# A change to a kernel

A Trainium2 kernel in raw Bass. Each change is traced through the code before it is run; then its result is given, and at the end why.

## The inputs

From the reference program:

~~~python
D_MODEL = 1024
BATCH = 1
SEQ = 256
DEPTH = 2
RET_HEADS = 8
RET_DK = 64
RET_DV = D_MODEL // RET_HEADS
RET_CHUNK = 128
RET_ROPE_BASE = 10000.0
ATT_HD = 64
ATT_HEADS = D_MODEL // ATT_HD
ATT_KV_HEADS = 4
WINDOW = 128
ATT_BLOCK = 128
ROPE_DIMS = ATT_HD // 4
ROPE_THETA = 500000.0
PEER_HEADS = 8
PEER_NKEYS = 128
PEER_EXPERTS = PEER_NKEYS * PEER_NKEYS
PEER_QDIM = 256
PEER_TOPK = 16
PEER_CHUNK = 128
EPS = 1e-6
NEG_INF = -1e30
kernel_name = "hybrid_retention_swa_peer_adaln"
_drawn_inputs = setup_inputs
def setup_inputs(seed: int = 0) -> dict:
    key = jax.random.key(seed)
    ks = jax.random.split(key, 18)
    D = D_MODEL
    in_w = 2 * RET_HEADS * RET_DK + 2 * RET_HEADS * RET_DV + ATT_HEADS * ATT_HD + 2 * ATT_KV_HEADS * ATT_HD + 2 * D
    nrm = jax.random.normal
    x = nrm(ks[0], (BATCH, SEQ, D), jnp.float32)
    c = nrm(ks[1], (BATCH, D), jnp.float32)
    positions = (jnp.arange(SEQ, dtype=jnp.int32)[None, :]
                 + jax.random.randint(ks[2], (BATCH, 1), 0, 1024, dtype=jnp.int32))
    ada_w = nrm(ks[3], (DEPTH, D, 6 * D), jnp.float32) * (0.2 * D ** -0.5)
    ada_b = nrm(ks[4], (DEPTH, 6 * D), jnp.float32) * 0.1
    norm1_g = 1.0 + 0.05 * nrm(ks[5], (DEPTH, D), jnp.float32)
    norm2_g = 1.0 + 0.05 * nrm(ks[6], (DEPTH, D), jnp.float32)
    w_in = nrm(ks[7], (DEPTH, D, in_w), jnp.float32) * D ** -0.5
    ret_gn_g = 1.0 + 0.05 * nrm(ks[8], (DEPTH, RET_HEADS * RET_DV), jnp.float32)
    sinks = 0.5 * nrm(ks[9], (DEPTH, ATT_HEADS), jnp.float32)
    w_out = nrm(ks[10], (DEPTH, D, D), jnp.float32) * D ** -0.5
    peer_wq = nrm(ks[11], (DEPTH, D, PEER_HEADS * PEER_QDIM), jnp.float32) * D ** -0.5
    peer_k1 = nrm(ks[12], (DEPTH, PEER_HEADS, PEER_NKEYS, PEER_QDIM // 2), jnp.float32) * (PEER_QDIM // 2) ** -0.5
    peer_k2 = nrm(ks[13], (DEPTH, PEER_HEADS, PEER_NKEYS, PEER_QDIM // 2), jnp.float32) * (PEER_QDIM // 2) ** -0.5
    peer_u = nrm(ks[14], (DEPTH, PEER_EXPERTS, D), jnp.float32) * D ** -0.5
    peer_v = nrm(ks[15], (DEPTH, PEER_EXPERTS, D), jnp.float32) * PEER_HEADS ** -0.5
    final_g = 1.0 + 0.05 * nrm(ks[16], (D,), jnp.float32)
    return {"x": x, "c": c, "positions": positions, "ada_w": ada_w, "ada_b": ada_b,
            "norm1_g": norm1_g, "norm2_g": norm2_g, "w_in": w_in, "ret_gn_g": ret_gn_g,
            "sinks": sinks, "w_out": w_out, "peer_wq": peer_wq, "peer_k1": peer_k1,
            "peer_k2": peer_k2, "peer_u": peer_u, "peer_v": peer_v, "final_g": final_g}
def setup_inputs(seed=0):
    import zlib
    import numpy as np
    out = dict(_drawn_inputs(seed))
    spreads = {}
    factors = {'norm1_g': 5.647, 'norm2_g': 5.557, 'ret_gn_g': 8.0, 'sinks': 32.762}
    for name, (base, spread) in spreads.items():
        noise = np.random.default_rng([zlib.crc32(name.encode()), seed]).standard_normal(out[name].shape)
        drawn = base * np.exp(spread * noise) if base else spread * noise
        out[name] = __import__('jax').numpy.asarray(drawn.astype(out[name].dtype))
    for name, factor in factors.items():
        out[name] = (out[name] * factor).astype(out[name].dtype)
    return out
~~~

## The kernel

This version passes the check below. Parts that the changes do not touch are left out, as marked.

~~~python
from contextlib import ExitStack
import concourse.bass as bass
import concourse.mybir as mybir
import numpy as np
F32 = mybir.dt.float32
F32R = mybir.dt.float32r
F16 = mybir.dt.float16
I32 = mybir.dt.int32
U32 = mybir.dt.uint32
ALU = mybir.AluOpType
ACT = mybir.ActivationFunctionType
AX_X = mybir.AxisListType.X
ds = bass.ds
P = 128
D = 1024
SEQ = 256
DEPTH = 2
EPS = 1e-6
KC = D // P
TB = SEQ // P
RH, RDK, RDV = 8, 64, 128
AH, AKV, AHD = 16, 4, 64
# ... lines 23 to 28 left out
C_RQ, C_RK, C_RV, C_AQ, C_AK, C_AV, C_GB, C_GA, C_RG = 0, 4, 8, 16, 24, 26, 28, 36, 44
V_HALF = 512
N_WIN = 52
N_ROT = 9
GA_RAW = 41
N_WOUT, N_WQ, N_U, N_V = KC, 2 * PH, NKEYS, NKEYS
# ... lines 35 to 43 left out
RING = 4
LONG = 16
N_MOD = 6 * KC
SH1, SC1, G1, SH2, SC2, G2 = range(0, N_MOD, KC)
# ... lines 48 to 54 stand in the diff
SWAPS = 4
BATCH = 8
N_GATE = SEQ // BATCH
POOL_TOK, ACT_TOK = 3, 4
GATE_SCALE = 1024.0
W_PJ = 0
W_DS = W_PJ + N_WIN * SEQ
DW = SEQ + P
W_PT0 = W_DS
W_HF = W_DS + RH * DW
W_SQ = W_HF + KC * SEQ
W_JUNK = W_SQ
W_ROT = W_SQ + 1024
W_DECAY = W_SQ + KC * SEQ
W_S0 = W_DECAY
W_PT1 = W_DECAY
W_TRIG = W_DECAY + RH * DW
W_MASK = W_TRIG + 4 * SEQ
W_VTOK = W_MASK + 2 * P
VW = D + AKV * AHD
W_S1 = W_VTOK + TB * VW
# ... lines 76 to 94 left out
def unit_at(i):
    pair, half, one = i // 4, i // 2 % 2, i % 2
    return PH * half + 2 * pair + one, 2 * pair + half
def gate_after(b):
    return G_FIRST + b * 50 // N_GATE
K_ID, K_ONE, K_IOTA = 0, 128, 256
K_FR, K_FA, K_EPS = 384, 385, 386
K_ALL = 388
# ... lines 103 to 109 stand in the diff
MAGIC = 12582912.0
PI_SAFE = 3.1415925
def ge(eng, sem, value):
    if isinstance(value, int) and value <= 0:
        return
    eng.wait_ge(sem, value)
class Steps:
    def __init__(self, eng, sem):
        self.eng, self.sem, self.n, self.shift = eng, sem, 0, 0
    def done(self, ins):
        ins.then_inc(self.sem, 1)
        self.n += 1
        return self.n + self.shift
    def wait(self, value=None):
        self.eng.wait_ge(self.sem, self.n + self.shift if value is None else value)
    def link(self, ins):
        self.done(ins)
        self.wait()
    def loop(self, count, per, body, first=0):
# ... lines 129 to 134 left out
def build(nc, x, c, positions, consts, decay, mask, vectors, ada, win, wout, wq, keys, u, v, out):
    ctx = ExitStack()
    with ctx:
        def sb(name, shape, dt=F32):
            return ctx.enter_context(nc.sbuf_tensor(name, shape, dt))
        def sem(name):
            return ctx.enter_context(nc.semaphore(name))
# ... lines 142 to 150 left out
        cond = sb("cond", [P, D])
        hot1 = sb("hot1", [P, 2, BATCH, NKEYS])
        hot2 = sb("hot2", [P, 2, BATCH, NKEYS])
        mod_ring1 = hot2[:].rearrange("p s b n -> p s (b n)")
        con = sb("con", [P, K_ALL])
        vec = sb("vec", [P, V_ALL])
        mod = sb("mod", [P, DEPTH, N_MOD])
        alpha = sb("alpha", [P, KC])
        rt = sb("rt", [P, 3, SEQ])
        mod_sum = sb("mod_sum", [P, 2 * MOD_GROUP])
        small = sb("small", [P, 2, 4, AH])
        moment = sb("moment", [P, 4, TB * RH])
        acted = sb("acted", [P, 2, SEQ])
# ... lines 164 to 169 stand in the diff
        eps = con[:, K_EPS:K_EPS + 1]
        def words(at, *shape):
            n = int(np.prod(shape))
            ap = big[:, at:at + n]
            if len(shape) == 1:
                return ap
            names = " ".join("abcd"[:len(shape)])
            return ap.rearrange(f"p ({names}) -> p {names}", **dict(zip("abcd", shape)))
        pj = words(W_PJ, N_WIN, SEQ)
        sq = words(W_SQ, KC, SEQ)
        hf = words(W_HF, KC, SEQ)
        decay_t = words(W_DECAY, RH, DW)
# ... lines 182 to 190 left out
        mod_first = words(W_PJ, MOD_FIRST, D)
        qt = words(W_QT, 2 * PH, SEQ)
        kt = words(W_KT, 2 * PH, NKEYS)
        score = words(W_SCORE, UNITS, 2 * NKEYS)
# ... lines 195 to 197 left out
        hot1h = hot1[:].rearrange("p s b n -> p (s b n)").bitcast(F16)[:, 0:2 * BATCH * NKEYS].rearrange(
            "p (s b n) -> p s b n", s=2, b=BATCH)
        hot2h = hot2[:].rearrange("p s b n -> p (s b n)").bitcast(F16).rearrange(
            "p (s b n c) -> p s b c n", s=2, b=BATCH, c=2)
        gate16 = rt[:, 2, :].bitcast(F16).rearrange("p (t c) -> p c t", c=2)
        acts = words(0, NKEYS, SEQ)
# ... lines 204 to 209 stand in the diff
        act_step, vec_step, unit_step = map(sem, ("act_step", "vec_step", "unit_step"))
# ... lines 211 to 216 stand in the diff
        keys_in = sem("keys_in")
        x_ready, sq_ready, ssq_ready, root_ready, scaled_x, hhi_ready, h_ready = map(sem, (
            "x_ready", "sq_ready", "ssq_ready", "root_ready", "scaled_x", "hhi_ready", "h_ready"))
        swap_in = [sem(f"swap_in{s}") for s in range(2)]
        sin_done, rotated, v_copied = map(sem, ("sin_done", "rotated", "v_copied"))
        ret_scored, ret_decayed, ret_out, ret_copied = map(sem, ("ret_scored", "ret_decayed", "ret_out", "ret_copied"))
        gn_mean, gn_sq, gn_std, gn_normed, gn_turned, gn_scaled, gates_in = map(sem, (
            "gn_mean", "gn_sq", "gn_std", "gn_normed", "gn_turned", "gn_scaled", "gates_in"))
        att_taken, mix_done = map(sem, ("att_taken", "mix_done"))
        att_scored, att_max, att_exp, att_prob, att_turned, att_copied, att_out = map(sem, (
            "att_scored", "att_max", "att_exp", "att_prob", "att_turned", "att_copied", "att_out"))
        att_masked = sem("att_masked")
        merged, mhi_ready, mlo_ready = map(sem, ("merged", "mhi_ready", "mlo_ready"))
        score_ready, score_copied = map(sem, ("score_ready", "score_copied"))
        shifted, exped, gates_ready, choice_turned, choices_ready = map(sem, (
            "shifted", "exped", "gates_ready", "choice_turned", "choices_ready"))
        hot1_ready, hot2_pool, hot2_act, hot2_dve, gate_mat, gate_used = map(sem, (
            "hot1_ready", "hot2_pool", "hot2_act", "hot2_dve", "gate_mat", "gate_used"))
        ones_ready, score_used, producted = map(sem, ("ones_ready", "score_used", "producted"))
        phi_ready, plo_ready = map(sem, ("phi_ready", "plo_ready"))
        y_done, y_copied, y_turned = map(sem, ("y_done", "y_copied", "y_turned"))
        result, stored = map(sem, ("result", "stored"))
        EV = E_ALL
        bank = lambda b: ps[:, b, :]
# ... lines 241 to 243 left out
        def _(sp):
            def load(src, i, j, base, l):
                n = base + RING * i + j
                ge(sp, lo_ready, n - RING + 1)
                sp.dma_start(raw[:, j, :], src(l, RING * i + j)).then_inc(raw_in[j], 16)
            ada_all = ada.rearrange("l n p d -> (l n) p d")
            def mod_load(n, s, used):
                ge(sp, mod_used, used)
                sp.dma_start(mod_ring1[:, s, :], ada_all[n]).then_inc(mod_in1[s], 16)
            def swap(l, g):
                c, half = (2 * g, RDK // 2) if g < 4 else (C_AQ + 2 * (g - 4), AHD // 8)
                ge(sp, rotated, N_ROT * l + g - 1)
                sp.wait_ge(out_taken, l * EV + evicted(c + 1) + 1)
# ... lines 257 to 277 stand in the diff
                base = l * N_BLOCKS
                for q, (count, src) in enumerate(srcs):
                    first = 0
                    def mods_behind(n):
                        for k in range(2, MOD_WIN):
                            if l == 0 and n == min(MOD_AT[k - 2] + 5, B_WQ - 1):
                                mod_load(MOD_FIRST + k, k % 2, MOD_FIRST + k - 1)
                    if q == 0:
                        if l:
                            for j in range(RING):
                                load(src, 0, j, base, l)
                            sp.wait_ge(block_done, l * N_BLOCKS)
                            sp.wait_ge(trig_out, 16)
                            sp.dma_start(words(W_TRIG, 4 * SEQ), trig_dram).then_inc(trig_in, 16)
                        sp.dma_start(words(W_DECAY, RH * DW), decay).then_inc(tables_in, 16)
                        sp.dma_start(mask_t, mask).then_inc(tables_in, 16)
# ... lines 294 to 299 stand in the diff
                        first = N_WIN // RING
                    if q == 1:
                        for k in range(N_WOUT):
                            load(src, k // RING, k % RING, base, l)
                            mods_behind(B_WOUT + k)
                        first = N_WOUT // RING
                    if q == 4 and l + 1 < DEPTH:
                        def both(i):
                            for j in range(RING):
                                load(src, i, j, base, l)
# ... lines 310 to 313 left out
                        sp.wait_ge(gate_used, (l + 1) * N_GATE)
# ... lines 315 to 319 left out
                        first = n_both
# ... lines 321 to 324 left out
                    if q == 1:
                        sp.wait_ge(att_out, TB * (l + 1))
                        sp.dma_start(words(W_KT, 2 * PH * NKEYS), keys[l]).then_inc(keys_in, 16)
                    base += count
            for k in range(0, KC, 2):
                sp.wait_ge(result, k + 2)
                sp.dma_start(out[:, k:k + 2, :], hf[:, k:k + 2, :]).then_inc(stored, 16)
            sp.wait_ge(stored, 16 * (KC // 2))
        @block.gpsimd
        def _(pool):
            for l in range(DEPTH):
                pool.wait_ge(choices_ready, 2 * (l + 1))
                pool.wait_ge(gates_ready, l + 1)
                def hot(i, first=False):
                    for s in range(2):
# ... lines 340 to 342 left out
                        for t in range(POOL_TOK):
                            col = ds(b * BATCH + t, 1)
                            last = nc.gpsimd.tensor_scalar(hot2[:, s, t, :], iota, rt[:, 1, col], rt[:, 2, col],
                                                           ALU.is_equal, ALU.mult)
# ... lines 347 to 350 left out
        def _(act):
            st = Steps(act, act_step)
            def round_hi(n, j):
                act.wait_ge(raw_in[j], (n - j) * (16 // RING) + 16)
                ge(act, block_done, n - 1)
                nc.scalar.copy(w_hi[:, j % 2, :], raw[:, j, :]).then_inc(hi_ready, 1)
            def take(n, dst, func, j):
# ... lines 358 to 367 stand in the diff
                if q == 0:
                    root_table()
                for k in range(KC):
# ... lines 371 to 377 stand in the diff
            def root(q):
                act.wait_ge(ssq_ready, q + 1)
                nc.scalar.activation(rs[:, 0, :], bank(E[1])[:, 0:SEQ], ACT.Abs_reciprocal_sqrt, bias=eps,
                                     scale=1.0 / D).then_inc(root_ready, 1)
# ... lines 382 to 389 stand in the diff
                                         ).then_inc(hhi_ready, 1)
            for l in range(DEPTH):
                norm(2 * l, SH1, l * N_BLOCKS)
                def copy_v(f):
                    act.wait_ge(block_done, l * N_BLOCKS + C_RV + 4 * (f + 1))
                    for t in range(TB):
                        nc.scalar.copy(vtok[:, t, V_HALF * f:V_HALF * (f + 1)], bank((E, M)[f][t])).then_inc(v_copied, 1)
                def copy_av():
                    act.wait_ge(block_done, l * N_BLOCKS + C_GB)
                    nc.scalar.copy(vtok[:, :, D:VW], bank(M[1]).rearrange("p (t n) -> p t n", t=TB)).then_inc(v_copied, 1)
# ... lines 400 to 430 left out
                def copy_p(b, g):
                    act.wait_ge(att_turned, 12 * l + 4 * b + g + 1)
                    if b == 0:
                        o = p_t[0][:, 4 * g:4 * g + 4, 0, :]
                        i_ = bank(M[g % 2]).rearrange("p (h n) -> p h n", h=4)
                    else:
                        o = p_t[1][:, 2 * g:2 * g + 2, :, :]
                        i_ = bank(M[g % 2]).rearrange("p (h k n) -> p h k n", h=2, k=2)
                    nc.scalar.copy(o, i_).then_inc(att_copied, 1)
                def merged_hi(g):
                    act.wait_ge(merged, 4 * l + g + 1)
                    o = h_hi[:, 2 * g:2 * g + 2, :] if g else p_hi[:]
                    nc.scalar.copy(o, hf[:, 2 * g:2 * g + 2, :]).then_inc(mhi_ready, 1)
                for m in range(N_WIN):
                    n = l * N_BLOCKS + m
                    round_hi(n + 2, (m + 2) % RING)
# ... lines 447 to 452 stand in the diff
                        copy_av()
                    if m in (14, 16, 18, 20):
                        copy_ret((m - 14) // 2)
# ... lines 456 to 462 left out
                    if 33 <= m < 37:
                        exps(0, m - 33)
                    if 35 <= m < 39:
# ... lines 466 to 471 stand in the diff
                    if m in (41, 42):
                        gb = pj[:, C_GB + 4 * (m - 41):C_GB + 4 * (m - 40), :]
                        nc.scalar.activation(gb, gb, ACT.Sigmoid).then_inc(gates_in, 1)
                    if m == 43:
                        ga = pj[:, C_GA:GA_RAW, :]
                        nc.scalar.activation(ga, ga, ACT.Sigmoid).then_inc(gates_in, 1)
# ... lines 478 to 487 left out
                def copy_scores(pair):
                    for g in (2 * pair, 2 * pair + 1):
                        act.wait_ge(score_ready, 8 * l + g + 1)
                        unit = PH * (g % 2) + 2 * pair
                        nc.scalar.copy(score[:, unit:unit + 2, :],
                                       bank(M[g % 2]).rearrange("p (a n) -> p a n", a=2)).then_inc(score_copied, 1)
# ... lines 494 to 499 left out
                def fill(g):
                    lo, hi = M_PROD + 4 * g, min(M_PROD + 4 * g + 4, N_U)
                    nc.scalar.copy(acts[:, lo:hi, :].rearrange("p m (h t) -> p (m h) t", h=2),
                                   ones.unsqueeze(1).broadcast_to([P, 2 * (hi - lo), P])).then_inc(ones_ready, 1)
                def hot(b):
                    if b >= 2:
                        act.wait_ge(gate_mat, l * N_GATE + b - 1)
                    for t in range(ACT_TOK):
                        o = hot2[:, b % 2, POOL_TOK + t, :]
                        col = b * BATCH + POOL_TOK + t
                        nc.scalar.activation(o, iota, ACT.Square, bias=rt[:, 1, col:col + 1], scale=-1.0).then_inc(act_step, 1)
                        st.n += 1
                    st.wait()
# ... lines 513 to 524 left out
                for m in range(N_U):
# ... lines 526 to 543 left out
                    nc.scalar.activation(o, bank(E[m % 2])[:, 0:SEQ], ACT.Gelu).then_inc(out_taken, 1)
# ... lines 545 to 578 left out
        def _(dve):
            st = Steps(dve, vec_step)
            us = Steps(dve, unit_step)
            tt, ts, stt = nc.vector.tensor_tensor, nc.vector.tensor_scalar, nc.vector.scalar_tensor_tensor
            def low(n, j):
                dve.wait_ge(hi_ready, n + 1)
                tt(w_lo[:, j % 2, :], raw[:, j, :], w_hi[:, j % 2, :].bitcast(F32), ALU.subtract).then_inc(lo_ready, 1)
            mod_all = mod[:].rearrange("p l n -> p (l n)")
            def mod_block(s, uses):
                dve.wait_ge(mod_in1[s], uses)
                row = mod_ring1[:, s, :]
                nc.vector.tensor_tensor_reduce(row, row, cond[:], 1.0, 0.0, ALU.mult, ALU.add,
                                               mod_sum[:, s:s + 1]).then_inc(mod_used, 1)
# ... lines 592 to 615 stand in the diff
                ssq = bank(E[1])[:, 0:SEQ]
                dve.wait_ge(root_ready, q + 1)
                st.link(tt(ysq, y0, y0, ALU.mult))
                st.link(stt(ysq, ssq, D * EPS, ysq, ALU.add, ALU.mult))
                st.link(stt(rstd, ysq, -3.0 * D, y0, ALU.add, ALU.mult))
            def gains(l, gain, sc, lo, hi):
                st.link(stt(alpha[:, lo:hi], mod[:, l, sc + lo:sc + hi], 1.0, vec[:, gain + lo:gain + hi], ALU.add, ALU.mult))
                st.link(ts(alpha[:, lo:hi], alpha[:, lo:hi], RSTD_FACTOR, None, ALU.mult))
            def scale(k):
                return stt(hf[:, k, :], xT[:, k, :], alpha[:, k:k + 1], rstd, ALU.mult, ALU.mult)
            def h_low(q, sh, k):
# ... lines 627 to 656 stand in the diff
                        h_low(q, sh, k - 1)
                    if k == LOW_AT:
                        low(n + 1, (n + 1) % RING)
                h_low(q, sh, KC - 1)
            st.link(nc.vector.tensor_copy(iota16[:], iota))
            for l in range(DEPTH):
# ... lines 663 to 670 stand in the diff
                    cosb = trig[:, a:a + 1, :].broadcast_to([P, 2, SEQ])
# ... lines 672 to 677 stand in the diff
                    dve.wait_ge(sin_done, N_ROT * l + g + 1)
                    st.wait()
                    tt(x2, x2, rot_tmp[:, g % 2], ALU.add).then_inc(rotated, 1)
                def decayed(h):
# ... lines 682 to 684 left out
                    tt(ds_t[:, h, :], bank(4 + h % 2)[:, 0:DW], decay_t[:, h, :], ALU.mult).then_inc(ret_decayed, 1)
                def centre(g):
                    dve.wait_ge(ret_copied, 4 * l + g + 1)
                    ts(moment[:, 1, 4 * g:4 * g + 4], moment[:, 0, 4 * g:4 * g + 4], -1.0 / RDV, None, ALU.mult
# ... lines 689 to 708 left out
                def shift(b):
# ... lines 710 to 712 left out
                    tt(sm[:, 3, :], sink, sm[:, 0, :], ALU.subtract).then_inc(att_max, 1)
# ... lines 714 to 723 left out
                def take_att(b):
                    dve.wait_ge(att_out, TB * l + b + 1)
                    dve.wait_ge(gates_in, 3 * l + 2)
                    for i in range(2):
                        tt(hf[:, 4 * i:4 * i + 4, P * b:P * (b + 1)],
                           bank((6 if b == 0 else 4) + i).rearrange("p (a t) -> p a t", a=4),
                           pj[:, C_GB + 4 * i:C_GB + 4 * i + 4, P * b:P * (b + 1)], ALU.mult).then_inc(att_taken, 1)
                def merge(g):
# ... lines 732 to 740 left out
                    tt(h2, h2, r2, ALU.add).then_inc(merged, 1)
                def merged_lo(g):
                    h2 = slice(2 * g, 2 * g + 2)
                    hi2, lo2 = (h_hi[:, h2, :], h_lo[:, h2, :]) if g else (p_hi[:], p_lo[:])
                    dve.wait_ge(mhi_ready, 4 * l + g + 1)
                    tt(lo2, hf[:, h2, :], hi2.bitcast(F32), ALU.subtract).then_inc(mlo_ready, 1)
                def mod_at(m):
                    if l == 0 and m in MOD_AT:
                        k = MOD_AT.index(m)
                        mod_block(k % 2, 16 * (k // 2 + 1))
                        if k % 2:
                            mod_bias(MOD_FIRST + k - 1, MOD_FIRST + k + 1)
                for m in range(N_WIN):
# ... lines 754 to 759 stand in the diff
                        decayed(m - 11)
                        decayed(m - 10)
                    mod_at(m)
                    if m in (16, 18, 20, 22):
# ... lines 764 to 791 left out
                for k in range(KC):
# ... lines 793 to 796 left out
                    stt(xT[:, k, :], bank(4 + k // 2)[:, SEQ * (k % 2):SEQ * (k % 2 + 1)],
                        mod[:, l, G1 + k:G1 + k + 1], xT[:, k, :], ALU.mult, ALU.add).then_inc(x_ready, 1)
# ... lines 799 to 864 left out
                def hot(b):
# ... lines 866 to 869 left out
                    tt(hot1h[:, b % 2], row16[:, b * BATCH:(b + 1) * BATCH].unsqueeze(2).broadcast_to([P, BATCH, P]),
                       iota16[:].unsqueeze(1).broadcast_to([P, BATCH, P]), ALU.is_equal).then_inc(hot1_ready, 1)
                    for t in range(POOL_TOK + ACT_TOK, BATCH):
                        col = b * BATCH + t
                        last = ts(hot2[:, b % 2, t, :], iota, rt[:, 1, col:col + 1], rt[:, 2, col:col + 1],
                                  ALU.is_equal, ALU.mult)
                    last.then_inc(hot2_dve, 1)
                def weigh(b, products):
# ... lines 878 to 880 left out
                    else:
                        dve.wait_ge(gate_used, l * N_GATE + b)
                    dve.wait_ge(gate_mat, l * N_GATE + b + 1)
# ... lines 884 to 890 stand in the diff
                    if weighed:
                        dve.wait_ge(gate_used, l * N_GATE + weighed)
                    tt(acts[:, m, :], acts[:, m, :], acted[:, m % 2, :], ALU.mult).then_inc(producted, 1)
                def low_p(m, s):
                    dve.wait_ge(phi_ready, l * N_V + m + 1)
                    tt(p_lo[:, s, :], acts[:, ds(m, 1), :].rearrange("p a t -> p (a t)"),
                       p_hi[:, s, :].bitcast(F32), ALU.subtract).then_inc(plo_ready, 1)
                weighed = products = 0
                for m in range(N_U):
# ... lines 900 to 905 left out
                    if m == N_U1:
# ... lines 907 to 912 left out
                        tt(gt, gt, sums.unsqueeze(2).broadcast_to([P, UNITS, TOPK]), ALU.mult).then_inc(gates_ready, 1)
                    if m == TURN_AT + 1:
# ... lines 915 to 917 left out
                        nc.vector.tensor_copy(rt[:, 1, :], bank(M[0])[:, 0:SEQ]).then_inc(choices_ready, 1)
                        us.link(ts(gate16[:, 1, :], turned_gate, GATE_SCALE, None, ALU.mult))
                        us.link(stt(gate16[:, 0, :], turned_gate, GATE_SCALE, gate16[:, 1, :], ALU.mult, ALU.subtract))
                        ts(neg[:], rt[:, 2, :].rearrange("p (b t) -> p b t", t=BATCH)[:, :, POOL_TOK:POOL_TOK + ACT_TOK], -2.0, None,
                           ALU.mult).then_inc(choices_ready, 1)
# ... lines 923 to 946 left out
                first = 0
                if l + 1 < DEPTH:
                    first = (DEPTH * N_MOD - MOD_V) // 2
# ... lines 950 to 956 left out
                for k in range(KC):
                    dve.wait_ge(y_turned, KC * l + k + 1)
                    stt(xT[:, k, :], bank(M[k % 2])[:, 0:SEQ], mod[:, l, G2 + k:G2 + k + 1], xT[:, k, :],
                        ALU.mult, ALU.add).then_inc(x_ready, 1)
# ... lines 961 to 964 left out
        def _(pe):
            mm, turn = nc.tensor.matmul, nc.tensor.transpose
            def project(n, e, j):
# ... lines 968 to 970 left out
                o = bank(E[s])[:, 0:SEQ]
                for k in range(KC):
                    w = w_hi[:, s, P * k:P * (k + 1)]
                    mm(o, w, h_hi[:, k, :], start=(k == 0), stop=False)
                    mm(o, w, h_lo[:, k, :], start=False, stop=False)
                pe.wait_ge(lo_ready, n + 1)
# ... lines 977 to 982 stand in the diff
                    mm(o[s], w_hi[:, s, P * k:P * (k + 1)], h_hi[:, k, :], start=(k == 0), stop=False)
                def with_lo(s, k):
                    return mm(o[s], w_hi[:, s, P * k:P * (k + 1)], h_lo[:, k, :], start=False, stop=(k == KC - 1))
                def low_with_hi(s, k):
                    mm(o[s], w_lo[:, s, P * k:P * (k + 1)], h_hi[:, k, :], start=False, stop=False)
                pe.wait_ge(hi_ready, n + 2)
# ... lines 989 to 994 stand in the diff
                    low_with_hi(0, k)
                    if k:
                        pe.wait_ge(h_ready, KC * q + k)
# ... lines 998 to 1005 left out
            def stage(l, base, first, count):
                def body(i, first, blocks):
                    for j in range(blocks):
                        m = base + first + blocks * i + j
                        project(l * N_BLOCKS + m, l * EV + evicted(m), (first + j) % RING)
                ahead = count if count < 2 * LONG else count % LONG
                body(0, first, ahead)
                if count > ahead:
                    with pe.Fori(0, count // LONG) as i:
                        body(i, first + ahead, LONG)
            def square_sum(q, k):
                pe.wait_ge(sq_ready, KC * q + k + 1)
                last = mm(bank(E[1])[:, 0:SEQ], ones, sq[:, k, :], start=(k == 0), stop=(k == KC - 1))
                if k == KC - 1:
                    last.then_inc(ssq_ready, 1)
# ... lines 1021 to 1026 stand in the diff
                    n = l * N_BLOCKS + m
                    s, f, q = m % 2, (m - C_RV) // 4, (m - C_RV) % 4
                    o = [bank(b) for b in (E, M)[f]]
                    def part(t, c, w, h):
                        return mm(o[t], h[:, 2 * q + c, P * t:P * (t + 1)], w[:, s, V_HALF * c:V_HALF * (c + 1)],
# ... lines 1032 to 1045 left out
                def project_av(m):
                    n = l * N_BLOCKS + m
                    s, r = m % 2, m - C_AV
                    def part(t, c, w, h):
# ... lines 1050 to 1065 left out
                def ret_score(i):
# ... lines 1067 to 1070 left out
                    half = [slice(RDK * a, RDK * (a + 1)) for a in range(2)]
# ... lines 1072 to 1164 left out
                for k in range(N_WOUT):
# ... lines 1166 to 1170 left out
                    def part(m, which):
# ... lines 1172 to 1196 left out
                def scores(pair):
                    if pair == 0:
                        pe.wait_ge(keys_in, 16 * (l + 1))
                    pe.wait_ge(out_taken, l * EV + E_WQ + 4 * pair + 4)
# ... lines 1201 to 1216 left out
                def gate(b):
                    if b >= 2:
                        pe.wait_ge(gate_used, l * N_GATE + b - 1)
                    pe.wait_ge(hot1_ready, l * N_GATE + b + 1)
                    pe.wait_ge(hot2_dve, l * N_GATE + b + 1)
                    pe.wait_ge(hot2_act, l * N_GATE + b + 1)
# ... lines 1223 to 1229 stand in the diff
                    last.then_inc(gate_mat, 1)
                for m in range(N_U1, N_U):
                    project(l * N_BLOCKS + B_U + m, l * EV + E_U + m, m % RING)
                    if m == TURN_AT:
                        pe.wait_ge(gates_ready, l + 1)
                        pe.wait_ge(score_copied, 8 * (l + 1))
                        for a in range(3):
                            for t in range(TB):
                                o = bank(M[a // 2])[:, SEQ * (a % 2) + P * t:SEQ * (a % 2) + P * (t + 1)]
# ... lines 1239 to 1245 left out
                def part(s, t, f, which, begin, close):
# ... lines 1247 to 1293 left out
def constants():
    con = np.zeros((P, K_ALL), np.float32)
# ... lines 1296 to 1313 left out
def kernel(x, c, positions, ada_w, ada_b, norm1_g, norm2_g, w_in, ret_gn_g, sinks, w_out,
# ... lines 1315 to 1317 left out
    arr = {k: np.asarray(a) for k, a in dict(
# ... lines 1319 to 1321 left out
    def blocks(w):
        l, d, n = w.shape
        return w.reshape(l, d // P, P, n // P, P).transpose(0, 3, 2, 1, 4).reshape(l, n // P, P, d)
    def cols(a):
        return a.reshape(-1, P).T
    con, decay, mask = constants()
    widths = dict(rq=512, rk=512, rv=1024, rg=1024, aq=1024, ak=256, av=256, ga=1024, gb=1024)
    at, start = {}, 0
    for name, w in widths.items():
        at[name] = np.arange(start, start + w)
        start += w
    heads = [h for a in (0, 8) for j in range(4) for h in (a + j, a + 4 + j)]
    at["aq"] = at["aq"].reshape(AH, AHD)[heads].reshape(-1)
    order = np.concatenate([at[n] for n in ("rq", "rk", "rv", "aq", "ak", "av", "gb", "ga", "rg")])
    win = blocks(arr["w_in"][:, :, order])
    rv, av = (arr["w_in"][:, :, at[n]] for n in ("rv", "av"))
    win[:, C_RV:C_AQ] = rv.reshape(DEPTH, 4, 2, P, 2, V_HALF).transpose(0, 4, 1, 3, 2, 5).reshape(DEPTH, C_AQ - C_RV, P, D)
    win[:, C_AV:C_GB] = av.reshape(DEPTH, 2, 4, P, SEQ).transpose(0, 1, 3, 2, 4).reshape(DEPTH, C_GB - C_AV, P, D)
    keys = np.stack([arr["peer_k1"], arr["peer_k2"]], axis=2)
# ... lines 1341 to 1353 stand in the diff
        "keys": keys.transpose(0, 4, 1, 2, 3).reshape(DEPTH, P, 2 * PH * NKEYS),
        "u": u5.transpose(0, 2, 4, 3, 1).reshape(DEPTH, NKEYS, P, D),
        "v": arr["peer_v"].reshape(DEPTH, NKEYS, NKEYS, D).transpose(0, 2, 1, 3),
    }
    nc = bacc.Bacc("TRN2", target_bir_lowering=False, num_devices=1, dynamic_dma_scratch_size=4096)
    arrays, args = {}, []
    for name, a in ins.items():
        a = np.ascontiguousarray(a)
# ... lines 1362 to 1368 left out
~~~

## The check

Each version is built for the chip and then run in the instruction-level simulator with its race detector on. The run must end, and the outputs must be finite and agree with the reference within bounds. A version can fail by a data race, a semaphore race, a deadlock, NaN or inf, wrong values, a read of memory that it has not written, or a refusal by the build. The simulator fills memory that was never written with NaN and refuses most reads of bytes that still belong to an earlier tile.

## Change 1, to the kernel above

~~~diff
--- before.py
+++ after.py
@@ -48,7 +48,8 @@
 MOD_FIRST = 2 * KC
 MOD_GROUP = 4
 MOD_V = G2
-MOD_AT = (0, 1, 3, 5, 7, 9, 12, 14, 16, 18, 19, 21, 23, 25, 27, 42, 43, 47, 49, 51, 54, 55, 56, 57)
+MOD_AT = (5, 7, 9, 11, 12, 13, 14, 16, 18, 19, 21, 23, 25, 27, 42, 43, 47, 49, 51, 53, 54, 55, 56, 57)
+PE_GROUP = 2
 MOD_WIN = MOD_V - MOD_FIRST
 assert len(MOD_AT) == MOD_WIN
 V_COPIES = 5
@@ -103,7 +104,8 @@
 V_N1, V_N2, V_GN, V_FIN = 0, 16, 32, 48
 V_ADAB = 56
 V_SINK = V_ADAB + DEPTH * N_MOD
-V_ALL = V_SINK + DEPTH * AH
+V_C = V_SINK + DEPTH * AH
+V_ALL = V_C + KC
 TWO_PI_1 = 6.28125
 TWO_PI_2 = float(np.float32(2 * np.pi - 6.28125))
 TWO_PI_3 = float(np.float32(2 * np.pi - 6.28125 - np.float64(np.float32(2 * np.pi - 6.28125))))
@@ -164,6 +166,7 @@
         iota16 = sb("iota16", [P, NKEYS], F16)
         row16 = sb("row16", [P, SEQ], F16)
         neg = sb("neg", [P, N_GATE, ACT_TOK])
+        cond_t = sb("cond_t", [P, KC])
         ps = ctx.enter_context(nc.psum_tensor("ps", [P, 8, 512], F32))
         trig_dram = nc.dram_tensor("trig_scratch", [P, 4 * SEQ], F32, kind="Internal").ap()
         ident, ones, iota = (con[:, a:a + P] for a in (K_ID, K_ONE, K_IOTA))
@@ -204,6 +207,8 @@
         rot_tmp = words(W_ROT, 2, 2, SEQ)
         rs = words(W_VTOK, 3, SEQ)
         tw = words(W_HF, 8, SEQ)
+        sig = words(W_S1, D)
+        turned_at = words(W_S1 + D, 2, SEQ)
         raw_in = [sem(f"raw_in{s}") for s in range(RING)]
         hi_ready, lo_ready, block_done, out_taken = map(sem, ("hi_ready", "lo_ready", "block_done", "out_taken"))
         small_in, vec_in, x_in, c_in, pos_in = map(sem, ("small_in", "vec_in", "x_in", "c_in", "pos_in"))
@@ -211,6 +216,8 @@
         sig_c, cond_ready, angles, trig_made, trig_out, trig_in = map(sem, (
             "sig_c", "cond_ready", "angles", "trig_made", "trig_out", "trig_in"))
         mod_in0 = [sem(f"mod_in0{g}") for g in range(MOD_FIRST // MOD_GROUP)]
+        scale_in = [sem(f"scale_in{g}") for g in range(MOD_FIRST // MOD_GROUP)]
+        scale_made, cond_t_ready = sem("scale_made"), sem("cond_t_ready")
         mod_in1 = [sem(f"mod_in1{s}") for s in range(2)]
         mod_used = sem("mod_used")
         tables_in = sem("tables_in")
@@ -257,21 +264,32 @@
                 for at in (0, half, RDK, RDK + half):
                     to = at + half if at % RDK == 0 else at - half
                     sp.dma_start(rot_tmp[to:to + half, g % 2], pj[at:at + half, c:c + 2, :]).then_inc(swap_in[g % 2], 16)
-            sp.dma_start(rs[:, 0, :].bitcast(I32), positions.partition_broadcast(P)).then_inc(pos_in, 16)
+            def mods_first(g, which):
+                for a in range(2):
+                    n = (SH1, SC1)[which] + 2 * g + a
+                    by_pe = which and g >= PE_GROUP
+                    sp.dma_start(mod_first[:, MOD_GROUP * g + 2 * which + a, :], ada[0, n]
+                                 ).then_inc(scale_in[g] if by_pe else mod_in0[g], 16)
+            def win_first(j):
+                load(lambda l, m: win[l, m], 0, j, 0, 0)
+            sp.dma_start(cond[:], c.partition_broadcast(P)).then_inc(c_in, 16)
+            sp.dma_start(vec[:], vectors).then_inc(vec_in, 16)
             sp.dma_start(con[:], consts).then_inc(small_in, 16)
-            sp.dma_start(cond[:], c.partition_broadcast(P)).then_inc(c_in, 16)
             sp.dma_start(xT[:], x).then_inc(x_in, 16)
-            sp.dma_start(vec[:], vectors).then_inc(vec_in, 16)
-            for g in range(MOD_FIRST // MOD_GROUP):
-                for j, n in enumerate((SH1 + 2 * g, SH1 + 2 * g + 1, SC1 + 2 * g, SC1 + 2 * g + 1)):
-                    sp.dma_start(mod_first[:, MOD_GROUP * g + j, :], ada[0, n]).then_inc(mod_in0[g], 16)
-                if g < RING // 2:
-                    for j in (2 * g, 2 * g + 1):
-                        load(lambda l, m: win[l, m], 0, j, 0, 0)
+            for g in range(2):
+                for which in range(2):
+                    mods_first(g, which)
+            win_first(0)
+            mods_first(2, 1)
+            win_first(1)
+            mods_first(2, 0)
+            mods_first(3, 1)
+            mods_first(3, 0)
+            sp.dma_start(turned_at[:, 0, :].bitcast(I32), positions.partition_broadcast(P)).then_inc(pos_in, 16)
+            for j in (2, 3):
+                win_first(j)
             for s in range(2):
                 mod_load(MOD_FIRST + s, s, 0)
-            sp.wait_ge(trig_made, 1)
-            sp.dma_start(trig_dram, words(W_TRIG, 4 * SEQ)).then_inc(trig_out, 16)
             srcs = [(N_WIN, lambda l, m: win[l, m]), (N_WOUT, lambda l, m: wout[l, m]),
                     (N_WQ, lambda l, m: wq[l, m]), (N_U, lambda l, m: u[l, m]), (N_V, lambda l, m: v[l, m])]
             for l in range(DEPTH):
@@ -294,6 +312,9 @@
                         for m in range(RING, N_WIN):
                             load(src, m // RING, m % RING, base, l)
                             mods_behind(m)
+                            if l == 0 and m == 2 * RING + 4:
+                                sp.wait_ge(trig_made, 2)
+                                sp.dma_start(trig_dram, words(W_TRIG, 4 * SEQ)).then_inc(trig_out, 16)
                             for g in range(N_ROT):
                                 if m == (2 * g + 5 if g < 4 else C_AQ + 2 * (g - 4) + 5):
                                     swap(l, g)
@@ -358,10 +379,10 @@
                 act.wait_ge(block_done, n + 1)
                 nc.scalar.activation(dst, bank(E[j % 2])[:, 0:SEQ], func).then_inc(out_taken, 1)
             act.wait_ge(c_in, 16)
-            nc.scalar.activation(words(W_SQ, D), cond[:], ACT.Sigmoid).then_inc(sig_c, 1)
-            act.wait_ge(angles, 4)
-            nc.scalar.activation(words(W_TRIG, 4 * SEQ), words(W_HF, 4 * SEQ), ACT.Sin).then_inc(trig_made, 1)
-            round_hi(0, 0)
+            nc.scalar.activation(sig, cond[:], ACT.Sigmoid).then_inc(sig_c, 1)
+            act.wait_ge(vec_in, 16)
+            nc.scalar.activation(cond_t[:], vec[:, V_C:V_C + KC], ACT.Sigmoid).then_inc(sig_c, 1)
+            act.wait_ge(small_in, 16)
             def root_table():
                 nc.scalar.activation(small[:, 0, 3, 0:1], eps, ACT.Abs_reciprocal_sqrt)
             def squares(q):
@@ -371,7 +392,6 @@
                     if q == 0:
                         if k == 0:
                             act.wait_ge(x_in, 16)
-                            act.wait_ge(cond_ready, 1)
                     else:
                         act.wait_ge(x_ready, KC * (q - 1) + k + 1)
                     nc.scalar.activation(sq[:, k, :], xT[:, k, :], ACT.Square).then_inc(sq_ready, 1)
@@ -382,8 +402,12 @@
             def norm(q, sh, n):
                 l = q // 2
                 squares(q)
-                round_hi(n + 1, (n + 1) % RING)
+                if q:
+                    round_hi(n + 1, (n + 1) % RING)
                 root(q)
+                if q == 0:
+                    round_hi(0, 0)
+                    round_hi(1, 1)
                 for k in range(KC):
                     act.wait_ge(scaled_x, KC * q + k + 1)
                     nc.scalar.activation(h_hi[:, k, :], hf[:, k, :], ACT.Identity, bias=mod[:, l, sh + k:sh + k + 1]
@@ -447,6 +471,11 @@
                     func = ACT.Copy if m < GA_RAW else ACT.Sigmoid if m < C_RG else ACT.Silu
                     if not (C_RV <= m < C_AQ or C_AV <= m < C_GB):
                         take(n, pj[:, m:m + 1, :], func, m)
+                    if l == 0 and m in (2, 5):
+                        a = (m - 2) // 3
+                        act.wait_ge(angles, 2 * a + 2)
+                        nc.scalar.activation(words(W_TRIG + 2 * a * SEQ, 2 * SEQ), words(W_HF + 2 * a * SEQ, 2 * SEQ), ACT.Sin
+                                             ).then_inc(trig_made, 1)
                     if m in (11, 15):
                         copy_v((m - 11) // 4)
                     if m == C_GB - 1:
@@ -466,6 +495,8 @@
                         copy_p(0, m - 35)
                     if 37 <= m < 41:
                         exps(1, m - 37)
+                    if l == 0 and m == 39:
+                        act.wait_ge(trig_out, 16)
                     if 39 <= m < 43:
                         copy_p(1, 2 * (m - 39))
                         copy_p(1, 2 * (m - 39) + 1)
@@ -592,24 +623,29 @@
             def mod_bias(n, used):
                 dve.wait_ge(mod_used, used)
                 st.link(tt(mod_all[:, ds(n, 2)], mod_sum[:, 0:2], vec[:, ds(V_ADAB + n, 2)], ALU.add))
-            dve.wait_ge(small_in, 16)
-            dve.wait_ge(pos_in, 16)
-            st.link(nc.vector.tensor_copy(rs[:, 1, :], rs[:, 0, :].bitcast(I32)))
-            for a in range(2):
+            def angle(a, half):
                 cosw, sinw, ang, turns = tw[:, 2 * a, :], tw[:, 2 * a + 1, :], tw[:, 4, :], tw[:, 5, :]
-                st.link(ts(ang, rs[:, 1, :], con[:, K_FR + a:K_FR + a + 1], None, ALU.mult))
-                st.link(ts(turns, ang, float(1 / (2 * np.pi)), MAGIC, ALU.mult, ALU.add))
-                st.link(ts(turns, turns, MAGIC, None, ALU.subtract))
-                for part in (TWO_PI_1, TWO_PI_2, TWO_PI_3):
-                    st.link(stt(ang, turns, -part, ang, ALU.mult, ALU.add))
-                ts(sinw, ang, PI_SAFE, -PI_SAFE, ALU.min, ALU.max).then_inc(angles, 1)
-                st.link(ts(ang, ang, float(np.pi / 2), None, ALU.add))
-                st.link(ts(turns, ang, PI_SAFE, -2 * float(np.pi), ALU.is_gt, ALU.mult))
-                st.link(tt(ang, ang, turns, ALU.add))
-                ts(cosw, ang, PI_SAFE, -PI_SAFE, ALU.min, ALU.max).then_inc(angles, 1)
-                dve.wait_ge(angles, 2 * a + 2)
+                if half == 0:
+                    if a == 0:
+                        dve.wait_ge(pos_in, 16)
+                        st.link(nc.vector.tensor_copy(turned_at[:, 1, :], turned_at[:, 0, :].bitcast(I32)))
+                    st.link(ts(ang, turned_at[:, 1, :], con[:, K_FR + a:K_FR + a + 1], None, ALU.mult))
+                    st.link(ts(turns, ang, float(1 / (2 * np.pi)), MAGIC, ALU.mult, ALU.add))
+                    st.link(ts(turns, turns, MAGIC, None, ALU.subtract))
+                    for part in (TWO_PI_1, TWO_PI_2, TWO_PI_3):
+                        st.link(stt(ang, turns, -part, ang, ALU.mult, ALU.add))
+                else:
+                    ts(sinw, ang, PI_SAFE, -PI_SAFE, ALU.min, ALU.max).then_inc(angles, 1)
+                    dve.wait_ge(angles, 2 * a + 1)
+                    st.link(ts(ang, ang, float(np.pi / 2), None, ALU.add))
+                    st.link(ts(turns, ang, PI_SAFE, -2 * float(np.pi), ALU.is_gt, ALU.mult))
+                    st.link(tt(ang, ang, turns, ALU.add))
+                    ts(cosw, ang, PI_SAFE, -PI_SAFE, ALU.min, ALU.max).then_inc(angles, 1)
+                    dve.wait_ge(angles, 2 * a + 2)
             dve.wait_ge(sig_c, 1)
-            tt(cond[:], cond[:], words(W_SQ, D), ALU.mult).then_inc(cond_ready, 1)
+            tt(cond[:], cond[:], sig, ALU.mult).then_inc(cond_ready, 1)
+            dve.wait_ge(sig_c, 2)
+            tt(cond_t[:], cond_t[:], vec[:, V_C:V_C + KC], ALU.mult).then_inc(cond_t_ready, 1)
             dve.wait_ge(cond_ready, 1)
             y0, ysq, rstd = rs[:, 0, :], rs[:, 1, :], rs[:, 2, :]
             def rstd_chain(q):
@@ -627,30 +663,36 @@
                 dve.wait_ge(hhi_ready, KC * q + k + 1)
                 stt(h_lo[:, k, :], hf[:, k, :], mod[:, q // 2, sh + k:sh + k + 1], h_hi[:, k, :].bitcast(F32),
                     ALU.add, ALU.subtract).then_inc(h_ready, 1)
+            def first_mods(g):
+                by_pe = g >= PE_GROUP
+                mine = 2 if by_pe else MOD_GROUP
+                at = MOD_GROUP * (g % 2)
+                for j in range(mine):
+                    dve.wait_ge(mod_in0[g], 16 * mine)
+                    row = mod_first[:, MOD_GROUP * g + j, :]
+                    nc.vector.tensor_tensor_reduce(row, row, cond[:], 1.0, 0.0, ALU.mult, ALU.add,
+                                                   mod_sum[:, at + j:at + j + 1]).then_inc(mod_used, MOD_GROUP // mine)
+                if g == 0:
+                    dve.wait_ge(vec_in, 16)
+                dve.wait_ge(mod_used, MOD_GROUP * (g + 1))
+                for which, first in enumerate((SH1, SC1)):
+                    n = first + 2 * g
+                    made = mod_sum[:, at + 2 * which:at + 2 * which + 2]
+                    if which and by_pe:
+                        dve.wait_ge(scale_made, g - PE_GROUP + 1)
+                        made = bank(4 + g - PE_GROUP)[:, 0:2]
+                    st.link(tt(mod[:, 0, n:n + 2], made, vec[:, V_ADAB + n:V_ADAB + n + 2], ALU.add))
+                gains(0, V_N1, SC1, 2 * g, 2 * g + 2)
             def norm(q, gain, sc, sh, n):
                 l = q // 2
                 if q:
                     rstd_chain(q)
                 for k in range(KC):
-                    if q == 0 and k % 2 == 0:
-                        g = k // 2
-                        dve.wait_ge(mod_in0[g], 16 * MOD_GROUP)
-                        at = MOD_GROUP * (g % 2)
-                        for j in range(MOD_GROUP):
-                            row = mod_first[:, MOD_GROUP * g + j, :]
-                            nc.vector.tensor_tensor_reduce(row, row, cond[:], 1.0, 0.0, ALU.mult, ALU.add,
-                                                           mod_sum[:, at + j:at + j + 1]).then_inc(mod_used, 1)
-                        pair = lambda ap: ap.rearrange("p (a k) -> p a k", a=2)[:, :, 2 * g:2 * g + 2]
-                        if g == 0:
-                            dve.wait_ge(vec_in, 16)
-                        dve.wait_ge(mod_used, MOD_GROUP * (g + 1))
-                        st.link(tt(pair(mod[:, 0, 0:MOD_FIRST]),
-                                   mod_sum[:, at:at + MOD_GROUP].rearrange("p (a k) -> p a k", a=2),
-                                   pair(vec[:, V_ADAB:V_ADAB + MOD_FIRST]), ALU.add))
-                        gains(0, gain, sc, 2 * g, 2 * g + 2)
-                        if g == 0:
+                    if q == 0 and k in (0, 4, 6):
+                        for g in ((0, 1) if k == 0 else (k // 2,)):
+                            first_mods(g)
+                        if k == 0:
                             rstd_chain(q)
-                            dve.wait_ge(trig_made, 1)
                             low(0, 0)
                     scale(k).then_inc(scaled_x, 1)
                     if k:
@@ -663,8 +705,6 @@
                 norm(2 * l, V_N1 + KC * l, SC1, SH1, l * N_BLOCKS)
                 if l:
                     dve.wait_ge(trig_in, 16 * l)
-                else:
-                    dve.wait_ge(trig_made, 1)
                 def rotate(g):
                     a = 0 if g < 4 else 2
                     c = 2 * g if g < 4 else C_AQ + 2 * (g - 4)
@@ -672,6 +712,8 @@
                     sinb = trig[:, a + 1:a + 2, :].broadcast_to([P, 2, SEQ])
                     x2 = pj[:, c:c + 2, :]
                     uses = (N_ROT + 1 - g % 2) // 2 * l + g // 2 + 1
+                    if l == 0:
+                        dve.wait_ge(trig_made, 1 if g < 4 else 2)
                     dve.wait_ge(swap_in[g % 2], 16 * SWAPS * uses)
                     st.done(tt(x2, x2, cosb, ALU.mult))
                     tt(rot_tmp[:, g % 2], rot_tmp[:, g % 2], sinb, ALU.mult).then_inc(sin_done, 1)
@@ -754,6 +796,8 @@
                     n = l * N_BLOCKS + m
                     if m:
                         low(n + 1, (m + 1) % RING)
+                    if l == 0 and m < 4:
+                        angle(m // 2, m % 2)
                     if m in (4, 6, 8, 10):
                         rotate((m - 4) // 2)
                     if m in (11, 13, 15, 17):
@@ -884,7 +928,7 @@
                     if products:
                         dve.wait_ge(producted, l * N_PROD + products)
                     a8 = acts[:, :, b * BATCH:(b + 1) * BATCH].rearrange("p i (h t) -> p i h t", h=2)
-                    g8 = ps[:, 2 + 2 * (b % 2):4 + 2 * (b % 2), :].rearrange("p h (i t) -> p i h t", t=BATCH // 2)
+                    g8 = ps[:, 2 + 2 * (b % 2):4 + 2 * (b % 2), :].rearrange("p h (t i) -> p i h t", t=BATCH // 2)
                     tt(a8, a8, g8, ALU.mult).then_inc(gate_used, 1)
                 def product(m, weighed):
                     dve.wait_ge(out_taken, l * EV + E_U + m + 1)
@@ -977,6 +1021,15 @@
                 for k in range(KC):
                     last = mm(o, w_lo[:, s, P * k:P * (k + 1)], h_hi[:, k, :], start=False, stop=(k == KC - 1))
                 last.then_inc(block_done, 1)
+            def first_scales(g):
+                if g == PE_GROUP:
+                    pe.wait_ge(cond_t_ready, 1)
+                pe.wait_ge(scale_in[g], 16 * 2)
+                for a in range(2):
+                    for k in range(KC):
+                        last = mm(bank(4 + g - PE_GROUP)[:, a:a + 1], mod_first[:, MOD_GROUP * g + 2 + a, P * k:P * (k + 1)],
+                                  cond_t[:, k:k + 1], start=(k == 0), stop=(k == KC - 1))
+                last.then_inc(scale_made, 1)
             def project_pair(q, n, e):
                 o = [bank(E[s])[:, 0:SEQ] for s in range(2)]
                 def with_hi(s, k):
@@ -989,6 +1042,8 @@
                 ge(pe, out_taken, e)
                 pe.wait_ge(lo_ready, n + 1)
                 for k in range(KC):
+                    if q == 0 and k == 3:
+                        first_scales(3)
                     pe.wait_ge(hhi_ready, KC * q + k + 1)
                     for s in range(2):
                         with_hi(s, k)
@@ -1021,6 +1076,7 @@
             pe.wait_ge(small_in, 16)
             for k in range(KC):
                 square_sum(0, k)
+            first_scales(2)
             for l in range(DEPTH):
                 project_pair(2 * l, l * N_BLOCKS, l * EV)
                 def project_v(m):
@@ -1223,7 +1279,7 @@
                     pe.wait_ge(hot2_pool, l * N_GATE + b + 1)
                     for h in range(2):
                         for t in range(BATCH // 2):
-                            o = bank(2 + 2 * (b % 2) + h).rearrange("p (i t) -> p t i", t=BATCH // 2)[:, t, :]
+                            o = bank(2 + 2 * (b % 2) + h)[:, P * t:P * (t + 1)]
                             k = BATCH // 2 * h + t
                             for c in (1, 0):
                                 last = mm(o, hot2h[:, b % 2, k, c, :], hot1h[:, b % 2, k, :], start=(c == 1), stop=(c == 0))
@@ -1341,13 +1397,16 @@
     u5 = arr["peer_u"].reshape(DEPTH, NKEYS, NKEYS, KC, P)
     vec = np.concatenate([
         cols(arr["norm1_g"]), cols(arr["norm2_g"]), cols(arr["ret_gn_g"]), cols(arr["final_g"]), cols(arr["ada_b"]),
-        np.broadcast_to(arr["sinks"].reshape(1, -1), (P, DEPTH * AH))], axis=1)
+        np.broadcast_to(arr["sinks"].reshape(1, -1), (P, DEPTH * AH)), cols(arr["c"])], axis=1)
+    ada = arr["ada_w"].transpose(0, 2, 1).reshape(DEPTH, N_MOD, P, D).copy()
+    by_pe = slice(SC1 + 2 * PE_GROUP, SC1 + KC)
+    ada[0, by_pe] = blocks(arr["ada_w"])[0, by_pe]
     ins = {
         "x": arr["x"].reshape(SEQ, KC, P).transpose(2, 1, 0),
         "c": arr["c"].reshape(D),
         "positions": arr["positions"].reshape(SEQ),
         "consts": con, "decay": decay, "mask": mask, "vectors": vec,
-        "ada": arr["ada_w"].transpose(0, 2, 1).reshape(DEPTH, N_MOD, P, D),
+        "ada": ada,
         "win": win,
         "wout": arr["w_out"].reshape(DEPTH, KC, P, D),
         "wq": blocks(arr["peer_wq"]),
~~~

### Trace

1. Hunks in order.
   - `MOD_AT` is rewritten and `PE_GROUP = 2` is added.
   - `V_C` appends 8 columns to `vec`; `cond_t` [P,8] is new.
   - `sig` and `turned_at` sit at `W_S1`; `scale_in[4]`, `scale_made` and `cond_t_ready` are new.
   - SP: the preamble loads are reordered, the `trig_made` wait is removed, and the `trig_dram` store moves to m == 12.
   - ACT: two sigmoids, `small_in` wait, `cond_ready` wait removed, `round_hi(0)` and `round_hi(1)` after `root`, Sin split over m = 2 and 5, `trig_out` wait at m = 39.
   - DVE: `angle` moves into m = 0..3, `first_mods` is new, `rotate` waits `trig_made`.
   - PE: `first_scales` writes banks 4 and 5. The gate PSUM layout becomes (t i).
   - Host: `ada[0, 12:16]` is re-laid and c is appended to `vec`.

2. Addresses in `big`, in words: `W_DS` 13312, `W_HF` 16384, `W_SQ` 18432, `W_ROT` 19456, `W_DECAY` 20480, `W_TRIG` 23552, `W_MASK` 24576, `W_VTOK` 24832, `W_S1` 27392. Thus `sig` is 27392..28416 and `turned_at` 28416..28928. `acts = words(0, NKEYS, SEQ)` reaches 32768, so both are in bounds. `mod_first` is 0..16384, `tw` 16384..18432, `sq` 18432..20480, `rs` 24832..25600: no overlap with the new names.

3. `MOD_AT` has 24 entries, equal to `MOD_V - MOD_FIRST` = 40-16. Can SP and DVE block each other? Load k is issued at `MOD_AT[k-2]+5`, or at 59 if that is less, and waits `mod_used` 16+k-1, that is block k-2.
   - First: k = 2 at n = 10; `load` needs `lo_ready` 7 and block 0 runs at DVE m = 5. DVE wants it at m = 9, after `low(10)`.
   - Middle: k = 5 at n = 16 needs `lo_ready` 13, from DVE m = 11, and block 3, also at m = 11. DVE wants it at 13.
   - Last: k = 23 at n = 59 needs block 21, at m = 55; DVE wants it at 57.
   
   In each case the load depends only on trips DVE has passed. The `mod_at` call in the wout loop is left out; trips 54..57 were already listed there.

4. SP's removed `trig_made` wait used to hold back the decay DMA. That DMA writes 20480..23552, and `sq` ends exactly at 20480. The mask DMA writes 24576..24832, below `rs`. Nothing is live in either range, so losing the wait exposes nothing.

5. Removed DVE waits. Without `small_in`, `iota` is read after `norm`, which passed `root_ready`; ACT waited `small_in` before `root`. `con[:, K_FR...]` is later still. `pos_in` moved into `angle(0,0)`. ACT's `cond_ready` wait guarded `sig` lying in `W_SQ`; `sig` no longer lies there.

6. Silu of c. ACT waits `c_in`, writes `sig`, then waits `vec_in` and writes `cond_t`. DVE waits `sig_c` 1, then 2, before the two products. Both increments come from ACT in FIFO order. `cond_t_ready` releases PE's read.

7. `first_mods` counts. For g = 0, 1: four DMAs give 64, and the wait is `16 * 4`. For g = 2, 3: two shift DMAs give 32 on `mod_in0`, and two scale DMAs give 32 on `scale_in`. `mod_used` goes 4, 8, then 2+2 to 12 and to 16, meeting `MOD_GROUP * (g + 1)`. An increment of 2 comes from a compute instruction. Is that legal? The Trainium skill's overview gives compute semaphores steps of 1, which leaves a little doubt; no printed builder check forbids an increment of 2.

8. Do the scale matmuls compute the right sum? `blocks` gives [n, q, 128k+p] = W[128k+q, 128n+p]. `lhsT` is row 4g+2+a, columns 128k.., and `rhs` is `cond_t[:, k]` = silu(c)[128k+q]. The product is out[p] summed over k, which is mod for column 128n+p. n = 8+2g+a is 12..15 for g = 2, 3, the host slice `SC1+4 .. SC1+8`. Fp32 operands match the form of `square_sum`.

9. Banks. `first_scales(2)` writes bank 4 and `first_scales(3)` bank 5. Column a = 1 begins with start after column 0 is complete; the skill's PSUM page says the start flag clears bits and not data, so column 0 survives. DVE reads bank 4 after `scale_made` 1 while PE may write bank 5: separate banks. The E line is left out, but E and M serve with banks 4..7 already taken by `bank(4 + k // 2)`, so the open pair in E is not disturbed. One PSUM input per DVE add is legal.

10. Cycle between PE and DVE? DVE at k = 4 needs `scale_made` 1, issued before `project_pair`. DVE at k = 6 needs `scale_made` 2, issued at PE k = 3, which follows `hhi_ready` 3 and `h_ready` 2; DVE has by then issued scales 0..5 and lows 0..4. `low(0, 0)` needs `hi_ready` 1, and ACT does `round_hi(0)` directly after `root`, before any `h_hi`. No cycle.

11. `mod_first` against `pj`: ACT's `take(0)` writes word 0 on after `block_done` 1. PE's reads of rows 10, 11, 14, 15 precede that block in PE order, and DVE's row writes precede the `h_ready` counts PE waits on. Covered.

12. Angles in `hf`. At m = 0 DVE writes tw[4] and tw[5] over hf[4] and hf[5]; the last `h_low` waited `hhi_ready` 8, so ACT has read them. Within `angle` each dependent step is linked or waits `angles` 1, 2, 3, 4. ACT at m = 2 waits `angles` 2, made at DVE m = 1 after `low(2)`, whose `round_hi(2)` is ACT m = 0. At m = 5 it waits 4, from DVE m = 3 with `low(4)`; `round_hi(4)` is ACT m = 2, ahead of that trip's Sin. Does a later `hf` write overtake Sin? `take_att` waits `att_out`, far past ACT m = 5.

13. `rotate(0)` at m = 4 waits `trig_made` 1; g >= 4 waits 2. SP at m = 12 waits 2: its `load(12)` already needed `low(8)`, hence `round_hi(8)` at ACT m = 6, after both Sins. The store's read of `W_TRIG` must end before p_t[1] covers it from `W_DECAY`: `act.wait_ge(trig_out, 16)` at m = 39 stands before the first `copy_p(1, ...)`.

14. `turned_at` is last read at DVE m = 2 and `sig` before `norm`. The region's attention use comes after `rotate`, tens of trips later, with PE and ACT fed by DVE's `rotated`. The writer lines are partly left out.

15. Gate layout: PE writes `[:, P*t:P*(t+1)]`, and DVE reads `"p h (t i) -> p i h t"` with t = 4. Element (i, h, t) is column 128t+i of bank h, the same token 4h+t. Each t group closes before the next start, so clearing bits loses nothing.

16. Weighing: no fault follows. Small remaining doubts are the increment of 2 and the left-out lines. The riskiest new access is the late DMA read of `W_TRIG`, closed by the wait at m = 39; next is the PE read of `mod_first` rows, closed by `block_done`. The forecast is a pass.

Verdict before the run: it passes the check (chance of passing: 85 in 100).

### Result

The version failed with a data race.

~~~text
RaceCondition: Single-core race (core 0)
READ(con) without proper synchronization with prior op WRITE(con) that updates small_in to 16, but this READ only waited on small_in >= 0. The prior op is SDMA packets on HWDGE queue of SP (qSPDynamicHW) engines 0,1,2,3,4,5,6,7,8,9,10,11,12,13,14,15 (#2 on engine 0).
Prior Instruction I-54 :  SP DMACopy out=[dt.float32@con_set:[[388, 128], [1, 388]]] in=[dt.float32@in_consts_set:[[388, 128], [1, 388]]] queue=qSPDynamicHW mode=Copy oob_is_err=True cce_op=AluOpType.bypass single_packet=False ant_dge_precooked=True  update:S[small_in]+=16
Current Instruction I-4576 : DVE TensorCopy wait:S[cond_ready]>=1 out=[dt.float16@iota16_set:[[128, 128], [1, 128]]] in=[dt.float32@con_set+256:[[388, 128], [1, 128]]]  update:S[vec_step]++1
~~~

## Trying a fix

Step 5 names the access but misplaces it. The copy of `iota` into `iota16` stands after the definition of `norm` and before `for l in range(DEPTH)`, so DVE issues it before any call of `norm` and before its first `root_ready` wait. The message shows DVE reading `con` at offset 256, which is `K_IOTA`, with only `cond_ready` 1 attached and `small_in` counted as 0. Up to there DVE has waited on `sig_c` and `cond_ready`. ACT's first increment of `sig_c` follows `c_in` and its second follows `vec_in`; both precede its own wait for `small_in`, so neither orders the `con` load. The change removed DVE's `small_in` wait. A repair can put that wait before the copy. There it also covers the later `con[:, K_FR + a]` reads in `angle`, and leaves the silu products ahead of it free of the wait.

~~~diff
--- before.py
+++ after.py
@@ -701,4 +701,5 @@
                         low(n + 1, (n + 1) % RING)
                 h_low(q, sh, KC - 1)
+            dve.wait_ge(small_in, 16)
             st.link(nc.vector.tensor_copy(iota16[:], iota))
             for l in range(DEPTH):
~~~

DVE now waits for the full 16 of the one DMA that counts on `small_in`, so `iota` has landed before the copy and the rope columns before `angle`. SP issues that DMA third, with no wait in front of it, so the new wait closes no cycle. No count or space changes. The risk that remains is a second fault hidden by this early stop: the increments of 2 on `mod_used`, or a left-out user of the `W_S1` or `W_TRIG` words. A pass is the likelier result. Chance of passing: 86 in 100.

The patched version passed the check.

The run confirms that DVE's wait for `small_in` closes the reported race and that no second fault stops the check; the patched version was not run on a chip. The patch cures the fault and keeps the change's other lines. Placing the copy after `norm(0)` would leave its order to the chain through `root_ready`; no run tested that.

## Why change 1 failed

The deciding rule is in the Trainium skill's DMA page: once the full increment of a DMA's completion semaphore has arrived, its data has landed; here nothing that DVE had waited on showed that `small_in` had reached 16. In the passing kernel DVE's preamble wait `dve.wait_ge(small_in, 16)` protected the copy of `iota`.

A chip is exposed too, since `iota16` feeds the `ALU.is_equal` that builds `hot1h`. Whether stale bytes would be read there was not tested.

The trace in hindsight. Step 5 went wrong: "Without `small_in`, `iota` is read after `norm`, which passed `root_ready`". It took a line printed below the `norm` definition as following a `norm` call. Step 6 had `c_in` and `vec_in` ahead of the two sigmoids, and step 1 lists ACT's `small_in` wait after them. Step 16's "no fault follows" rests on step 5 and falls with it.

For `con[:, K_FR...]` the step holds, because `angle` runs after `norm(0)` has waited on `root_ready`.

Step 3 says trips 54..57 were already listed but omits that 53, also a wout trip, is new; its load still waits only for trips that DVE has passed. Step 7's doubt about an increment of 2 is unfounded for this check: the patched version keeps it and passed.

To carry over. When a change deletes an early wait on a load, list that engine's reads of the loaded tensor in execution order, placing each line by the calls around it and not by the function bodies printed above it. Each read needs another chain back to that load's completion.
